# Per-head placement in PSUM for the softmax attention and indexer scores, with the matching reads of probabilities, row sums and bias

A Trainium2 kernel in raw Bass, reviewed for correctness before it was run.

## The reference

~~~python
import math
import jax, jax.numpy as jnp
from jax import lax
import numpy as np
D_MODEL = 1024
BATCH = 1
SEQ = 256
DEPTH = 1
D_MIX = D_MODEL
D_A = D_MIX // 2
D_B = D_MIX - D_A
A_GROUPS = 8
A_GROUP_DIM = D_A // A_GROUPS
CHUNK = 128
B_HEADS = 8
HEAD_DIM = D_B // B_HEADS
DILATED_BRANCHES = ((128, 1), (512, 4), (2048, 16))
ROPE_THETA = 10000.0
D_IN = 2 * D_A + 3 * D_B
N_KEYS = 128
N_EXPERTS = N_KEYS * N_KEYS
PEER_HEADS = 8
PEER_TOPK = 16
D_KEY = 256
PEER_TOKEN_BLOCK = 128
EPS = 1e-6
def rms_norm(x, g):
    xf = x.astype(jnp.float32)
    y = xf * lax.rsqrt(jnp.mean(xf * xf, axis=-1, keepdims=True) + EPS)
    return (y * g.astype(jnp.float32)).astype(x.dtype)
def layer_norm(x, g, b):
    xf = x.astype(jnp.float32)
    mu = jnp.mean(xf, axis=-1, keepdims=True)
    var = jnp.mean(jnp.square(xf - mu), axis=-1, keepdims=True)
    y = (xf - mu) * lax.rsqrt(var + EPS)
    return (y * g.astype(jnp.float32) + b.astype(jnp.float32)).astype(x.dtype)
def rope_tables(seq):
    pos = jnp.arange(seq, dtype=jnp.float32)
    inv = 1.0 / (ROPE_THETA ** (jnp.arange(0, HEAD_DIM, 2, dtype=jnp.float32) / HEAD_DIM))
    ang = pos[:, None] * inv[None, :]
    return jnp.cos(ang)[:, None, :], jnp.sin(ang)[:, None, :]
def apply_rope(t, cos, sin):
    tf = t.astype(jnp.float32)
    t1, t2 = tf[..., :HEAD_DIM // 2], tf[..., HEAD_DIM // 2:]
    return jnp.concatenate([t1 * cos - t2 * sin, t2 * cos + t1 * sin], axis=-1).astype(t.dtype)
def spatial_gating(u, v, ln_g, ln_b, w_s, b_s):
    B, S, _ = u.shape
    v = layer_norm(v, ln_g, ln_b)
    vc = v.reshape(B, S // CHUNK, CHUNK, A_GROUPS, A_GROUP_DIM)
    mixed = jnp.einsum('gpq,bnqgc->bnpgc', w_s, vc) + b_s.T[None, None, :, :, None]
    return u * mixed.reshape(B, S, D_A)
def to_residue(t, d):
    B, S = t.shape[:2]
    t = t.reshape((B, S // d, d) + t.shape[2:])
    t = jnp.swapaxes(t, 1, 2)
    return t.reshape((B * d, S // d) + t.shape[3:])
def from_residue(t, d, B):
    L = t.shape[1]
    t = t.reshape((B, d, L) + t.shape[2:])
    t = jnp.swapaxes(t, 1, 2)
    return t.reshape((B, L * d) + t.shape[3:])
def banded_attention(q, k, v, half_window):
    N, L, H, hd = q.shape
    blk = half_window
    nb = -(-L // blk)
    pad = nb * blk - L
    qb = jnp.pad(q, ((0, 0), (0, pad), (0, 0), (0, 0))).reshape(N, nb, blk, H, hd)
    kp = jnp.pad(k, ((0, 0), (blk, pad + blk), (0, 0), (0, 0))).reshape(N, nb + 2, blk, H, hd)
    vp = jnp.pad(v, ((0, 0), (blk, pad + blk), (0, 0), (0, 0))).reshape(N, nb + 2, blk, H, hd)
    kw = jnp.concatenate([kp[:, :-2], kp[:, 1:-1], kp[:, 2:]], axis=2)
    vw = jnp.concatenate([vp[:, :-2], vp[:, 1:-1], vp[:, 2:]], axis=2)
    s = jnp.einsum('nbqhd,nbkhd->nbhqk', qb, kw).astype(jnp.float32) * (HEAD_DIM ** -0.5)
    blocks = jnp.arange(nb)[:, None] * blk
    qpos = blocks + jnp.arange(blk)[None, :]
    kpos = blocks - blk + jnp.arange(3 * blk)[None, :]
    rel = kpos[:, None, :] - qpos[:, :, None]
    valid = (jnp.abs(rel) <= half_window) & (kpos >= 0)[:, None, :] & (kpos < L)[:, None, :]
    s = jnp.where(valid[None, :, None], s, -jnp.inf)
    m = jnp.max(s, axis=-1, keepdims=True)
    p = jnp.exp(s - m)
    l = jnp.sum(p, axis=-1)
    o = jnp.einsum('nbhqk,nbkhd->nbqhd', p, vw.astype(jnp.float32))
    l_t = jnp.swapaxes(l, 2, 3)
    o = o / l_t[..., None]
    lse = jnp.swapaxes(m[..., 0], 2, 3) + jnp.log(l_t)
    o = o.reshape(N, nb * blk, H, hd)[:, :L]
    lse = lse.reshape(N, nb * blk, H)[:, :L]
    return o, lse
def dilated_attention(q, k, v):
    B = q.shape[0]
    outs, lses = [], []
    for window, dil in DILATED_BRANCHES:
        half_window = window // (2 * dil)
        o, lse = banded_attention(to_residue(q, dil), to_residue(k, dil), to_residue(v, dil), half_window)
        outs.append(from_residue(o, dil, B))
        lses.append(from_residue(lse, dil, B))
    w = jax.nn.softmax(jnp.stack(lses, axis=0), axis=0)
    return jnp.sum(w[..., None] * jnp.stack(outs, axis=0), axis=0)
def peer(xn, w_query, sub_keys, expert_u, expert_v):
    B, S, D = xn.shape
    xt = xn.reshape((B * S) // PEER_TOKEN_BLOCK, PEER_TOKEN_BLOCK, D)
    def block(xb):
        q = (xb @ w_query).reshape(PEER_TOKEN_BLOCK, PEER_HEADS, 2, D_KEY // 2)
        s = jnp.einsum('thpc,pkc->thpk', q, sub_keys).astype(jnp.float32)
        s1, i1 = lax.top_k(s[:, :, 0], PEER_TOPK)
        s2, i2 = lax.top_k(s[:, :, 1], PEER_TOPK)
        cand = (s1[..., :, None] + s2[..., None, :]).reshape(PEER_TOKEN_BLOCK, PEER_HEADS, PEER_TOPK * PEER_TOPK)
        sc, ci = lax.top_k(cand, PEER_TOPK)
        e = (jnp.take_along_axis(i1, ci // PEER_TOPK, axis=-1) * N_KEYS
             + jnp.take_along_axis(i2, ci % PEER_TOPK, axis=-1))
        g = jax.nn.softmax(sc, axis=-1)
        u = expert_u[e]
        act = jax.nn.gelu(jnp.einsum('td,thkd->thk', xb, u).astype(jnp.float32))
        return jnp.einsum('thk,thkd->td', (g * act).astype(xb.dtype), expert_v[e])
    return lax.map(block, xt).reshape(B, S, D)
def first_inputs(seed: int = 0) -> dict:
    key = jax.random.key(seed)
    ks = jax.random.split(key, 17)
    f32 = jnp.float32
    n = lambda k, shape: jax.random.normal(k, shape, dtype=f32)
    return {
        "x": n(ks[0], (BATCH, SEQ, D_MODEL)),
        "norm1_g": 1.0 + 0.02 * n(ks[1], (DEPTH, D_MODEL)),
        "w_in": n(ks[2], (DEPTH, D_MODEL, D_IN)) * D_MODEL ** -0.5,
        "ln_v_g": 1.0 + 0.02 * n(ks[3], (DEPTH, D_A)),
        "ln_v_b": 0.02 * n(ks[4], (DEPTH, D_A)),
        "w_spatial": n(ks[5], (DEPTH, A_GROUPS, CHUNK, CHUNK)) * CHUNK ** -0.5,
        "b_spatial": 0.02 * n(ks[6], (DEPTH, A_GROUPS, CHUNK)),
        "out_norm_a_g": 1.0 + 0.02 * n(ks[7], (DEPTH, D_A)),
        "out_norm_b_g": 1.0 + 0.02 * n(ks[8], (DEPTH, D_B)),
        "w_out": n(ks[9], (DEPTH, D_MIX, D_MODEL)) * D_MIX ** -0.5,
        "norm2_g": 1.0 + 0.02 * n(ks[10], (DEPTH, D_MODEL)),
        "w_query": n(ks[11], (DEPTH, D_MODEL, PEER_HEADS * D_KEY)) * D_MODEL ** -0.5,
        "sub_keys": n(ks[12], (DEPTH, 2, N_KEYS, D_KEY // 2)) * (D_KEY // 2) ** -0.5,
        "expert_u": n(ks[13], (DEPTH, N_EXPERTS, D_MODEL)) * D_MODEL ** -0.5,
        "expert_v": n(ks[14], (DEPTH, N_EXPERTS, D_MODEL)) * PEER_HEADS ** -0.5,
        "final_norm_g": 1.0 + 0.02 * n(ks[15], (D_MODEL,)),
    }
def first_block(x, norm1_g, w_in, ln_v_g, ln_v_b, w_spatial, b_spatial, out_norm_a_g, out_norm_b_g,
              w_out, norm2_g, w_query, sub_keys, expert_u, expert_v, final_norm_g):
    B, S, _ = x.shape
    cos, sin = rope_tables(S)
    for layer in range(DEPTH):
        h = rms_norm(x, norm1_g[layer])
        proj = h @ w_in[layer]
        u_a, v_a, q, k, v = jnp.split(
            proj, [D_A, 2 * D_A, 2 * D_A + D_B, 2 * D_A + 2 * D_B], axis=-1)
        a_out = spatial_gating(jax.nn.gelu(u_a), jax.nn.gelu(v_a), ln_v_g[layer], ln_v_b[layer],
                               w_spatial[layer], b_spatial[layer])
        q = apply_rope(q.reshape(B, S, B_HEADS, HEAD_DIM), cos, sin)
        k = apply_rope(k.reshape(B, S, B_HEADS, HEAD_DIM), cos, sin)
        v = v.reshape(B, S, B_HEADS, HEAD_DIM)
        b_out = dilated_attention(q, k, v).reshape(B, S, D_B).astype(x.dtype)
        mix = jnp.concatenate([rms_norm(a_out, out_norm_a_g[layer]),
                               rms_norm(b_out, out_norm_b_g[layer])], axis=-1)
        x = x + mix @ w_out[layer]
        x = x + peer(rms_norm(x, norm2_g[layer]), w_query[layer], sub_keys[layer],
                     expert_u[layer], expert_v[layer])
    return rms_norm(x, final_norm_g)
DEPTH_2 = 2
CHUNK_2 = 64
QBLOCK = 128
HEAD_DIM_2 = 64
HEADS_A = 8
HEADS_B = 8
WIDTH_A = HEADS_A * HEAD_DIM_2
WIDTH_B = HEADS_B * HEAD_DIM_2
D_MIX_2 = WIDTH_A + WIDTH_B
IDX_HEADS = 8
IDX_DIM = 64
TOPK_MAX = 256
N_BUCKETS = 32
MAX_DISTANCE = 128
ALPHA = (2.0 * DEPTH_2) ** 0.25
DN_BETA = (8.0 * DEPTH_2) ** -0.25
LN_EPS = 1e-5
SPLIT_SIZES = (WIDTH_A, WIDTH_A, WIDTH_A, WIDTH_A,
               WIDTH_B, WIDTH_B, WIDTH_B, WIDTH_B,
               IDX_HEADS * IDX_DIM, IDX_DIM, IDX_HEADS)
N_IN = int(sum(SPLIT_SIZES))
SPLIT_POINTS = tuple(int(v) for v in np.cumsum(SPLIT_SIZES)[:-1])
V_COLS = ((2 * WIDTH_A, 3 * WIDTH_A), (4 * WIDTH_A + 2 * WIDTH_B, 4 * WIDTH_A + 3 * WIDTH_B))
def layer_norm_2(h, g, b):
    hf = h.astype(jnp.float32)
    mu = jnp.mean(hf, axis=-1, keepdims=True)
    var = jnp.mean(jnp.square(hf - mu), axis=-1, keepdims=True)
    out = (hf - mu) * lax.rsqrt(var + LN_EPS) * g.astype(jnp.float32) + b.astype(jnp.float32)
    return out.astype(h.dtype)
def t5_bucket(rel):
    half = N_BUCKETS // 2
    max_exact = half // 2
    ret = jnp.where(rel > 0, half, 0)
    n = jnp.abs(rel)
    nf = jnp.maximum(n, 1).astype(jnp.float32)
    large = max_exact + (jnp.log(nf / max_exact) / math.log(MAX_DISTANCE / max_exact)
                         * (half - max_exact)).astype(jnp.int32)
    large = jnp.minimum(large, half - 1)
    return ret + jnp.where(n < max_exact, n, large)
def to_blocks(a):
    b, s = a.shape[:2]
    a = a.reshape((b, s // QBLOCK, QBLOCK) + a.shape[2:])
    return jnp.moveaxis(a, 1, 0)
def from_blocks(a):
    nblk, b = a.shape[:2]
    a = jnp.moveaxis(a, 0, 1)
    return a.reshape(b, nblk * QBLOCK, -1)
def stick_breaking_attention(q, k, v):
    b, s_len, h, d = q.shape
    scale = 1.0 / math.sqrt(d)
    key_pos = jnp.arange(s_len, dtype=jnp.int32)
    def block(args):
        qb, blk = args
        t = blk * QBLOCK + jnp.arange(QBLOCK, dtype=jnp.int32)
        z = jnp.einsum('bqhd,bshd->bhqs', qb, k).astype(jnp.float32) * scale
        strict = key_pos[None, :] < t[:, None]
        log_rest = jnp.where(strict, jax.nn.log_sigmoid(-z), 0.0)
        tail = lax.cumsum(log_rest, axis=3, reverse=True) - log_rest
        a = jnp.where(strict, jnp.exp(jax.nn.log_sigmoid(z) + tail), 0.0)
        return jnp.einsum('bhqs,bshd->bqhd', a.astype(v.dtype), v)
    nblk = s_len // QBLOCK
    out = lax.map(block, (to_blocks(q), jnp.arange(nblk, dtype=jnp.int32)))
    return from_blocks(out)
def dsa_sparse_attention(q, k, v, q_idx, k_idx, w_idx, rel_bias, topk):
    b, s_len, h, d = q.shape
    scale = 1.0 / math.sqrt(d)
    key_pos = jnp.arange(s_len, dtype=jnp.int32)
    gather = jax.vmap(lambda arr, idx: arr[idx])
    def block(args):
        qb, qib, wib, blk = args
        t = blk * QBLOCK + jnp.arange(QBLOCK, dtype=jnp.int32)
        rel = jax.nn.relu(jnp.einsum('bqhd,bsd->bqhs', qib, k_idx).astype(jnp.float32))
        score = jnp.einsum('bqhs,bqh->bqs', rel, wib.astype(jnp.float32))
        chunk_end = (t // CHUNK_2 + 1) * CHUNK_2
        admissible = key_pos[None, :] < chunk_end[:, None]
        score = jnp.where(admissible[None], score, -jnp.inf)
        vals, idx = lax.top_k(score, topk)
        valid = vals > -jnp.inf
        kg = gather(k, idx)
        vg = gather(v, idx)
        logits = jnp.einsum('bqhd,bqkhd->bqhk', qb, kg).astype(jnp.float32) * scale
        bias = rel_bias[t5_bucket(idx - t[None, :, None])]
        logits = logits + jnp.swapaxes(bias, -1, -2).astype(jnp.float32)
        logits = jnp.where(valid[:, :, None, :], logits, -jnp.inf)
        p = jax.nn.softmax(logits, axis=-1)
        return jnp.einsum('bqhk,bqkhd->bqhd', p.astype(vg.dtype), vg)
    nblk = s_len // QBLOCK
    out = lax.map(block, (to_blocks(q), to_blocks(q_idx), to_blocks(w_idx),
                          jnp.arange(nblk, dtype=jnp.int32)))
    return from_blocks(out)
def hybrid_layer(x, w_in, w_out, ln_g, ln_b, rel_bias, topk):
    b, s_len, _ = x.shape
    proj = jnp.einsum('bsd,dn->bsn', x, w_in)
    qA, kA, vA, gA, qB, kB, vB, gB, qI, kI, wI = jnp.split(proj, SPLIT_POINTS, axis=-1)
    heads = lambda a, hh: a.reshape(b, s_len, hh, HEAD_DIM_2)
    oA = stick_breaking_attention(heads(qA, HEADS_A), heads(kA, HEADS_A), heads(vA, HEADS_A))
    oB = dsa_sparse_attention(heads(qB, HEADS_B), heads(kB, HEADS_B), heads(vB, HEADS_B),
                              qI.reshape(b, s_len, IDX_HEADS, IDX_DIM), kI, wI,
                              rel_bias, topk)
    mix = jnp.concatenate([oA * jax.nn.silu(gA), oB * jax.nn.silu(gB)], axis=-1)
    y = jnp.einsum('bsm,md->bsd', mix, w_out)
    return layer_norm_2(ALPHA * x + y, ln_g, ln_b)
def second_inputs(seed: int = 0) -> dict:
    key = jax.random.key(seed)
    k_x, k_in, k_out, k_g, k_b, k_rb = jax.random.split(key, 6)
    x = jax.random.normal(k_x, (BATCH, SEQ, D_MODEL), jnp.float32)
    col_scale = np.ones((N_IN,), np.float32)
    for lo, hi in V_COLS:
        col_scale[lo:hi] = DN_BETA
    w_in = (jax.random.normal(k_in, (DEPTH_2, D_MODEL, N_IN), jnp.float32)
            * (D_MODEL ** -0.5) * jnp.asarray(col_scale))
    w_out = jax.random.normal(k_out, (DEPTH_2, D_MIX_2, D_MODEL), jnp.float32) * (D_MIX_2 ** -0.5) * DN_BETA
    ln_g = 1.0 + 0.02 * jax.random.normal(k_g, (DEPTH_2, D_MODEL), jnp.float32)
    ln_b = 0.02 * jax.random.normal(k_b, (DEPTH_2, D_MODEL), jnp.float32)
    rel_bias = 0.5 * jax.random.normal(k_rb, (N_BUCKETS, HEADS_B), jnp.float32)
    return {"x": x, "w_in": w_in, "w_out": w_out, "ln_g": ln_g, "ln_b": ln_b,
            "rel_bias": rel_bias}
def second_block(x, w_in, w_out, ln_g, ln_b, rel_bias):
    seq_len = x.shape[1]
    topk = min(TOPK_MAX, seq_len // 4)
    h = x
    for layer in range(DEPTH_2):
        h = hybrid_layer(h, w_in[layer], w_out[layer], ln_g[layer], ln_b[layer], rel_bias, topk)
    return h
def setup_inputs(seed=0):
    out = dict(first_inputs(seed))
    for name, value in second_inputs(seed + 1).items():
        if name != "x":
            out[name + "_2"] = value
    return out
def reference(
    x, norm1_g, w_in, ln_v_g, ln_v_b, w_spatial, b_spatial, out_norm_a_g, out_norm_b_g, w_out,
    norm2_g, w_query, sub_keys, expert_u, expert_v, final_norm_g, w_in_2, w_out_2, ln_g_2,
    ln_b_2, rel_bias_2,
):
    x = first_block(
        x, norm1_g, w_in, ln_v_g, ln_v_b, w_spatial, b_spatial, out_norm_a_g, out_norm_b_g,
        w_out, norm2_g, w_query, sub_keys, expert_u, expert_v, final_norm_g,
    )
    return second_block(
        x, w_in_2, w_out_2, ln_g_2, ln_b_2, rel_bias_2,
    )
_drawn_inputs = setup_inputs
def setup_inputs(seed=0):
    import zlib
    import numpy as np
    out = dict(_drawn_inputs(seed))
    spreads = {}
    factors = {'ln_v_g': 3.63,
     'ln_v_b': 3.498,
     'b_spatial': 3.227,
     'out_norm_a_g': 3.397,
     'out_norm_b_g': 3.49,
     'norm2_g': 3.085,
     'final_norm_g': 2.819,
     'rel_bias_2': 6.848}
    for name, (base, spread) in spreads.items():
        noise = np.random.default_rng([zlib.crc32(name.encode()), seed]).standard_normal(out[name].shape)
        drawn = base * np.exp(spread * noise) if base else spread * noise
        out[name] = __import__('jax').numpy.asarray(drawn.astype(out[name].dtype))
    for name, factor in factors.items():
        out[name] = (out[name] * factor).astype(out[name].dtype)
    return out
~~~

## The kernel before

This version failed with a data race:

~~~text
PsumBankConflict: PSUM bank conflict (core 0): PE WRITE(W4) and the earlier PE WRITE(W4) both use PSUM bank 0, partitions 0-31, and nothing orders them: the earlier instruction is PE instruction #130 and engine PE is only synchronized with PE instructions through #129. PSUM collision: two Tensor Engine matmuls from different row tiles (stationary operands at SBUF partitions 0 and 64, tiling mode 64x128) write the same PSUM bank quadrant (partitions 0-127 and 0-127) without ordering. The PE array runs different row tiles of one tiling mode concurrently; on trn2 this is NRT error 1004 (PSUM_COLLISION) at 4 or more fp32 columns per matmul and silently wrong sums at 1-2 columns. Order the two with a semaphore wait, or put them on different banks. (neuron-cc's scheduler fences such pairs, in a pass concourse does not run; Tile serializes the accesses to each PSUM bank.)
Prior Instruction I-691 :  PE Matmult wait:S[grp_free1]>=4 out=[dt.float32@W4_set:[[2048, 128], [1, 256]]] in=[dt.float32@H_set+16384:[[32768, 64], [1, 256]], dt.float32@H_set+15360:[[32768, 64], [1, 128]]] start_tensor_calc=True stop_tensor_calc=True tile_size=(64, 128) tile_position=(0, 0) 
Current Instruction I-692 :  PE Matmult out=[dt.float32@W4_set+256:[[2048, 128], [1, 256]]] in=[dt.float32@H_set+2113536:[[32768, 64], [1, 256]], dt.float32@H_set+2112512:[[32768, 64], [1, 128]]] start_tensor_calc=True stop_tensor_calc=True tile_size=(64, 128) tile_position=(64, 0) 
~~~

Parts that the change does not touch are left out, as marked.

~~~python
import math
from contextlib import ExitStack
import numpy as np
import concourse.bass as bass
from concourse import mybir
F32 = mybir.dt.float32
U32 = mybir.dt.uint32
ALU = mybir.AluOpType
ACT = mybir.ActivationFunctionType
AX = mybir.AxisListType
P = 128
T = 256
NB = T // P
D = 1024
KC = D // P
HD = 64
NH = 8
NK = 128
TOPK = 16
LAYERS = 2
EPS = 1e-6
LN_EPS = 1e-5
SCALE = HD ** -0.5
ALPHA = (2.0 * LAYERS) ** 0.25
BIG = 1e30
GONE = 3e38
SLOTS = 4
UNIT = 1024
U_AHEAD = 64
IDX_TOPK = 64
N_PICK = IDX_TOPK // 8
BUCKETS = 32
SPAN = 2 * T
TABLE = NH * SPAN
def constants():
    parts = {}
    parts["ident"] = np.eye(P)
    pos = np.arange(T, dtype=np.float32)
    inv = (1.0 / np.float32(10000.0 ** (np.arange(0, HD, 2) / HD)).astype(np.float32)).astype(np.float32)
    ang = pos[:, None] * inv[None, :]
    cos, sin = np.cos(ang), np.sin(ang)
# ... lines 42 to 47 left out
    parts["iota"] = np.tile(np.arange(P), (P, 1))
# ... lines 49 to 63 left out
    for name, a in parts.items():
        where[name] = (at, a.shape[1])
        at += a.shape[1]
    return where, np.concatenate([np.asarray(a, np.float32) for a in parts.values()], 1)
U_IN = 0
U_OUT = U_IN + 20
U_QUERY = U_OUT + 8
U_PEER1 = U_QUERY + 16
U_PEER2 = U_PEER1 + U_AHEAD
U_LAYER = U_PEER2 + 3 * (NK - U_AHEAD)
UNITS_PER_LAYER = 9 * 4 + 1 + 8
G_OUT, G_QUERY, G_LAYER, G_PER_LAYER = 5, 7, 11, 12
def units_through(g):
    if g < G_OUT:
        return U_IN + 4 * (g + 1)
    if g < G_QUERY:
        return U_OUT + 4 * (g - G_OUT + 1)
    if g < G_LAYER:
        return U_QUERY + 4 * (g - G_QUERY + 1)
    layer, j = divmod(g - G_LAYER, G_PER_LAYER)
    return U_LAYER + layer * UNITS_PER_LAYER + (4 if j == 0 else 4 * j + 1)
def program(nc, x, consts, cols, rows, wsT, bsT, skT, w_in, w_out, w_query, exp_u, exp_v, w2, w2_ki, w2_wi, w_out2,
            lng2, rel_bias, scratch, skewed, out):
    where, _ = constants()
    with ExitStack() as ctx:
        sb = lambda name, shape, dt=F32: ctx.enter_context(nc.sbuf_tensor(name, shape, dt))
        psum = lambda name, shape: ctx.enter_context(nc.psum_tensor(name, shape, F32))
        sem = lambda name: ctx.enter_context(nc.semaphore(name))
        cst = sb("cst", [P, sum(n for _, n in where.values())])
        const = lambda name: cst[:, where[name][0]:where[name][0] + where[name][1]]
        ident, iota, suffix, ones = const("ident"), const("iota"), const("suffix"), const("ones")
        cos = const("cos").rearrange("p (b c) -> p b c", b=NB)
        sin = const("sin").rearrange("p (b c) -> p b c", b=NB)
        dilated = const("dilated").rearrange("p (b c) -> p b c", b=NB)
        admit = const("admit").rearrange("p (b c) -> p b c", b=NB)
        X = sb("X", [P, NB, D])
        XT2 = sb("XT2", [P, KC, T])
        gain = sb("gain", [P, 3, KC])
        bias_s = sb("bias_s", [P, NH])
        keysT = sb("keysT", [P, 2, NK])
        w_idx = sb("w_idx", [P, LAYERS, KC, NH])
        relb = sb("relb", [P, NH])
        relrow = sb("relrow", [P, SPAN])
# ... lines 107 to 110 left out
        lsum = sb("lsum", [P, NH])
        rsum = sb("rsum", [P, NH])
        V16 = sb("V16", [P, NB, 2 * NH, TOPK])
        IX = sb("IX", [P, NB, 2 * NH, TOPK], U32)
        IXF = sb("IXF", [P, NB, 2 * NH, TOPK])
        SC = sb("SC", [P, NB, NH, TOPK])
        CI = sb("CI", [P, NB, NH, TOPK], U32)
        CH = sb("CH", [P, 2, NB, NH, TOPK], U32)
        CF = sb("CF", [P, 2, NB, NH, TOPK])
        PICK = sb("PICK", [P, 3, NB, P])
        PICKT = sb("PICKT", [P, 3, T])
        gs = sb("gs", [P, NB, 2, NH])
        HOT = sb("HOT", [P, 2, 8, P])
        TG = sb("TG", [P, 2, T])
        WI = sb("WI", [P, NB, NH])
        zeros = sb("zeros", [P, P])
        m8 = sb("m8", [P, 8])
        H = sb("H", [P, NK, T])
# ... lines 129 to 135 left out
        XN = place(2048).rearrange("p (b d) -> p b d", b=NB)
        HT = place(2048).rearrange("p (c t) -> p c t", c=KC)
        SM = place(2048).rearrange("p (h s) -> p h s", h=NH)
        PT = place(2048).rearrange("p (h k t) -> p h k t", h=NH, k=NB)
        MIX = place(2048).rearrange("p (b d) -> p b d", b=NB)
        shared_end = at[0]
        UA = place(1024).rearrange("p (b d) -> p b d", b=NB)
        VA = place(1024).rearrange("p (b d) -> p b d", b=NB)
        VV = place(1024).rearrange("p (b d) -> p b d", b=NB)
        QK = place(2048).rearrange("p (b d) -> p b d", b=NB)
        QKT = place(2048).rearrange("p (c t) -> p c t", c=KC)
        WST = place(1024).rearrange("p (g q) -> p g q", g=NH)
        LV = place(1024)
        LVG, LVB = LV[:, 0:512], LV[:, 512:1024]
        ROT = place(1024).rearrange("p (n d) -> p n d", n=2)
        at[0] = U_AHEAD * T
        QT = place(4096).rearrange("p (n t) -> p n t", n=2 * NH)
        SS = place(4096).rearrange("p (b n k) -> p b n k", b=NB, n=2 * NH)
        WK = place(4096).rearrange("p (b n k) -> p b n k", b=NB, n=2 * NH)
        CAND = place(4096).rearrange("p (b h k) -> p b h k", b=NB, h=NH)
        EQ = SS.rearrange("p b n k -> p b (n k)")
        CWK = QT.rearrange("p n t -> p (n t)").rearrange("p (b h k) -> p b h k", b=NB, h=NH)
        at[0] = shared_end
        FT = [place(1024).rearrange("p (c t) -> p c t", c=4) for _ in range(5)]
        QIT, QAT, KAT, QBT, KBT = FT
        KIT = place(256)
        TM = [place(1024).rearrange("p (b d) -> p b d", b=NB) for _ in range(4)]
        VAT, GAT, VBT, GBT = TM
        Z = place(3072).rearrange("p (h q) -> p h q", h=NH)
        SP_ = place(3072).rearrange("p (h q) -> p h q", h=NH)
        EA = place(3072).rearrange("p (h q) -> p h q", h=NH)
        BT = place(3072).rearrange("p (h c) -> p h c", h=NH)
        BM = XN.rearrange("p b d -> p (b d)").rearrange("p (h s) -> p h s", h=NH)
        SCO = place(768).rearrange("p (n s) -> p n s", n=3)
        FG = SM.rearrange("p h s -> p (h s)")[:, 0:D]
        LNG = XT2[:, 0:4, :].rearrange("p c t -> p (c t)")
        LNB = XT2[:, 4:8, :].rearrange("p c t -> p (c t)")
        YT = BT.rearrange("p h c -> p (h c)")[:, 0:2048].rearrange("p (c t) -> p c t", c=KC)
# ... lines 174 to 253 left out
        def _(pool):
# ... lines 255 to 269 left out
            pool.wait_ge(y_added, NB)
            pool.dma_start(BT, bass.AP(skewed.tensor, T - P - 1, [[TABLE, P], [SPAN, NH], [1, 3 * P]])).then_inc(bias_in, 16)
            pool.dma_start(FG, rows[:, 1024:2048]).then_inc(ln_in, 16)
            for layer in range(LAYERS):
# ... lines 274 to 279 left out
        def _(pe):
            unit = [0]
            grp = [0]
            def used(ins):
                ins.then_inc(unit_used, 1)
                unit[0] += 1
            def arrived():
                u = unit[0]
                pe.wait_ge(slot_in[u % SLOTS], 16 * (u // SLOTS + 1))
                return ring[:, u % SLOTS, :]
            def begin_group():
                g = grp[0]
                if g >= 2:
                    pe.wait_ge(grp_free[g % 2], 2 * (g // 2))
                return 2 * (g % 2)
            def end_group():
                grp[0] += 1
            def group_rows(src):
                b0 = begin_group()
                for j in range(4):
                    w = arrived().rearrange("p (k n) -> p k n", k=2)
                    for kk in range(2):
                        k = 2 * j + kk
                        for tb in range(NB):
                            last = pe.matmul(A4[:, b0 + tb, :], src[:, k, tb * P:(tb + 1) * P], w[:, kk, :],
                                             start=k == 0, stop=k == KC - 1)
                    used(last)
# ... lines 307 to 310 left out
                    w = arrived().rearrange("p (k n) -> p k n", k=2)
                    for kk in range(2):
                        k = 2 * j + kk
                        for m in range(4):
                            last = pe.matmul(A8[:, 2 * b0 + m, :], w[:, kk, m * P:(m + 1) * P], src[:, k, :],
                                             start=k == 0 and m % 2 == 0, stop=k == KC - 1 and m % 2 == 1,
                                             skip_group_check=True)
                    used(last)
                end_group()
            def transpose_pass(n, src):
                if n:
                    pe.wait_ge(tr_act, 4 * n)
                    pe.wait_ge(tr_dve, 4 * n)
                for c in range(KC):
                    for tb in range(NB):
                        last = pe.transpose(W8[:, c, tb * P:(tb + 1) * P], src[:, tb, c * P:(c + 1) * P], ident)
                    if c % 2:
                        last.then_inc(tr_done, 1)
            def attention(r, tb, q, k, v):
                for h in range(NH):
                    lo = HD * (h % 2)
                    last = pe.matmul(W8[:, h, :], q[lo:lo + HD, h // 2, tb * P:(tb + 1) * P],
                                     k[lo:lo + HD, h // 2, :], start=True, stop=True)
                last.then_inc(att_scores, 1)
                pe.wait_ge(att_exp, r + 1)
                for h in range(NH):
                    for kb in range(NB):
                        last = pe.transpose(W8[:, h, kb * P:(kb + 1) * P], SM[:, h, kb * P:(kb + 1) * P], ident)
                last.then_inc(att_pT, 1)
                pe.wait_ge(att_ptA, r + 1)
                pe.wait_ge(att_ptD, r + 1)
                if r:
                    pe.wait_ge(att_out, r)
                for h in range(NH):
                    for kb in range(NB):
                        last = pe.matmul(A4[:, 3, h * HD:(h + 1) * HD], PT[:, h, kb, :],
                                         v[:, kb, h * HD:(h + 1) * HD], start=kb == 0, stop=kb == NB - 1)
                last.then_inc(att_pv, 1)
            pe.wait_ge(small_in[0], 16)
            pe.wait_ge(late_in, 48)
            pe.matmul(A4[0:NH, 3, :], relb[0:BUCKETS, :], const("bucket")[0:BUCKETS, :], start=True, stop=True)\
                .then_inc(rel_done, 1)
            pe.wait_ge(rows_ready, NB)
            transpose_pass(0, XN)
            pe.wait_ge(tr_act, 4)
            pe.wait_ge(tr_dve, 4)
            for g in range(5):
                if g == 1:
                    pe.wait_ge(rel_out, 1)
                group_rows(HT)
            pe.wait_ge(wst_in, 16)
            pe.wait_ge(grp_free[0], 2 * 3)
            for tb in range(NB):
                pe.wait_ge(vn_ready, tb + 1)
                for g in range(NH):
                    last = pe.matmul(A4[:, tb, g * HD:(g + 1) * HD], WST[:, g, :], VA[:, tb, g * HD:(g + 1) * HD],
                                     start=True, stop=True)
                last.then_inc(spat_done, 1)
# ... lines 369 to 462 left out
            for layer in range(LAYERS):
# ... lines 464 to 492 left out
                for half in range(2):
# ... lines 494 to 496 left out
                    for hh in range(4):
                        h = 4 * half + hh
                        lo = HD * (h % 2)
                        pe.matmul(W4[:, hh, 0:T], KAT[lo:lo + HD, h // 2, 0:P], QAT[lo:lo + HD, h // 2, :],
                                  start=True, stop=True)
                        last = pe.matmul(W4[:, hh, T:T + P], KAT[lo:lo + HD, h // 2, P:T], QAT[lo:lo + HD, h // 2, P:T],
                                         start=True, stop=True)
                    last.then_inc(z_done, 1)
# ... lines 505 to 509 left out
                        last = pe.matmul(W4[:, hh, T:T + P], suffix, SP_[:, h, T:T + P], start=True, stop=True)
                    last.then_inc(tail_done, 1)
                pe.wait_ge(stick_exp, 2 * (layer + 1))
                if layer:
                    pe.wait_ge(att_out, NB * (layer + 1))
                for h in range(NH):
                    c = slice(h * HD, (h + 1) * HD)
                    pe.matmul(A4[:, 0, c], EA[:, h, 0:P], VAT[:, 0, c], start=True, stop=True)
                for h in range(NH):
                    c = slice(h * HD, (h + 1) * HD)
                    pe.matmul(A4[:, 1, c], EA[:, h, P:T], VAT[:, 0, c], start=True, stop=False)
                    last = pe.matmul(A4[:, 1, c], EA[:, h, T:T + P], VAT[:, 1, c], start=False, stop=True)
                last.then_inc(stick_done, 1)
                pe.wait_ge(tail_sub, 2 * (layer + 1))
                for tb in range(NB):
                    r = NB * (layer + 1) + tb
                    if tb:
                        pe.wait_ge(att_ptA, r)
                        pe.wait_ge(att_ptD, r)
                    for h in range(NH):
                        lo = HD * (h % 2)
                        last = pe.matmul(W8[:, h, :], QIT[lo:lo + HD, h // 2, tb * P:(tb + 1) * P], KIT[lo:lo + HD, :],
                                         start=True, stop=True)
                    last.then_inc(idx_done, 1)
                    pe.wait_ge(idx_relu, NB * layer + tb + 1)
                    attention(r, tb, QBT, KBT, VBT)
                pe.wait_ge(mix_ready, 2 * NB * (layer + 1))
                pe.wait_ge(att_ptA, NB * (layer + 2))
                pe.wait_ge(att_ptD, NB * (layer + 2))
                transpose_pass(5 + 2 * layer, MIX)
                pe.wait_ge(tr_act, 4 * (6 + 2 * layer))
                pe.wait_ge(tr_dve, 4 * (6 + 2 * layer))
                for g in range(2):
                    group_rows(HT)
        @block.scalar
        def _(act):
            steps = [0]
            squares = [0]
            def step(ins):
                ins.then_inc(act_step, 1)
                steps[0] += 1
                act.wait_ge(act_step, steps[0])
            def rms(tb, src, junk, width, slot):
# ... lines 553 to 555 left out
                act.activation(stat[:, tb, slot + 2:slot + 3], stat[:, tb, slot + 1:slot + 2], ACT.Sqrt)\
                    .then_inc(sqrt_done, 1)
            def transpose_out(n, dst, g):
                for c in range(KC // 2):
                    act.wait_ge(tr_done, KC // 2 * n + c // 2 + 1)
                    scale = 1.0 if g is None else gain[:, g, c:c + 1]
                    act.activation(dst[:, c, :], W8[:, c, :], ACT.Copy, scale=scale).then_inc(tr_act, 1)
            def attention(r):
                act.wait_ge(att_max, r + 1)
                for h in range(NH):
                    last = act.activation(SM[:, h, :], SM[:, h, :], ACT.Exp, bias=nmax[:, h:h + 1],
                                          accum_out=lsum[:, h:h + 1])
                last.then_inc(att_exp, 1)
                act.wait_ge(att_pT, r + 1)
                if r:
                    act.wait_ge(att_pv, r)
                act.activation(PT[:, 0:4, :, :].rearrange("p h k t -> p (h k t)"), W4[:, 0:2, :].rearrange("p a b -> p (a b)"),
                               ACT.Copy).then_inc(att_ptA, 1)
            act.wait_ge(x_in, 16)
            for tb in range(NB):
                rms(tb, X[:, tb, :], XN[:, tb, :], D, 0)
            act.wait_ge(rel_done, 1)
            act.activation(relrow[0:NH, :], A4[0:NH, 3, :], ACT.Copy).then_inc(rel_out, 1)
            act.wait_ge(small_in[1], 16)
            transpose_out(0, HT, 0)
            for g, dst in enumerate((UA, VA)):
                act.wait_ge(unit_used, units_through(g))
                for tb in range(NB):
                    act.activation(dst[:, tb, :], A4[:, 2 * g + tb, :], ACT.Gelu_apprx_tanh).then_inc(grp_free[g], 1)
            for tb in range(NB):
                act.wait_ge(sq_done, tb + 1)
                act.activation(stat[:, tb, 5:6], stat[:, tb, 4:5], ACT.Sqrt).then_inc(sqrt_done, 1)
            act.wait_ge(unit_used, units_through(4))
            for tb in range(NB):
                act.activation(VV[:, tb, :], A4[:, tb, :], ACT.Copy).then_inc(grp_free[0], 1)
            transpose_out(1, QKT, None)
            for tb in range(NB):
# ... lines 593 to 641 left out
            for layer in range(LAYERS):
                g0 = G_LAYER + G_PER_LAYER * layer
                transpose_out(4 + 2 * layer, HT, None)
                def out_cols(g, dst):
                    act.wait_ge(unit_used, units_through(g))
                    act.activation(dst[:, 0:2, :], A8[:, 4 * (g % 2):4 * (g % 2) + 2, :], ACT.Copy)\
                        .then_inc(grp_free[g % 2], 1)
                out_cols(g0, QIT)
                act.wait_ge(unit_used, units_through(g0 + 1))
                act.activation(KIT, A4[:, 2 * ((g0 + 1) % 2), 0:T], ACT.Copy).then_inc(grp_free[(g0 + 1) % 2], 1)
                out_cols(g0 + 2, QAT)
                out_cols(g0 + 3, KAT)
                for g, dst, f in ((g0 + 4, VAT, ACT.Copy), (g0 + 5, GAT, ACT.Silu)):
                    act.wait_ge(unit_used, units_through(g))
                    for tb in range(NB):
                        act.activation(dst[:, tb, :], A4[:, 2 * (g % 2) + tb, :], f).then_inc(grp_free[g % 2], 1)
                out_cols(g0 + 6, QBT)
                out_cols(g0 + 7, KBT)
                for g, dst, f in ((g0 + 8, VBT, ACT.Copy), (g0 + 9, GBT, ACT.Silu)):
                    act.wait_ge(unit_used, units_through(g))
                    for tb in range(NB):
                        act.activation(dst[:, tb, :], A4[:, 2 * (g % 2) + tb, :], f).then_inc(grp_free[g % 2], 1)
                for half in range(2):
                    n = 2 * layer + half
# ... lines 666 to 674 left out
                for tb in range(NB):
                    r = NB * (layer + 1) + tb
                    act.wait_ge(idx_done, NB * layer + tb + 1)
                    act.wait_ge(att_pT, r)
                    act.activation(SM[:, :, :], W8[:, :, :], ACT.Relu).then_inc(idx_relu, 1)
                    attention(r)
                transpose_out(5 + 2 * layer, HT, None)
# ... lines 682 to 685 left out
        def _(dve):
            steps = [0]
            roots = [0]
            def step(ins):
                ins.then_inc(dve_step, 1)
                steps[0] += 1
                dve.wait_ge(dve_step, steps[0])
            def inverse_root(tb, slot):
                roots[0] += 1
                dve.wait_ge(sqrt_done, roots[0])
                step(dve.reciprocal(stat[:, tb, slot + 3:slot + 4], stat[:, tb, slot + 2:slot + 3]))
                return stat[:, tb, slot + 3:slot + 4]
            def transpose_out(n, dst, g):
                for c in range(KC // 2, KC):
                    dve.wait_ge(tr_done, KC // 2 * n + c // 2 + 1)
                    if g is None:
                        ins = dve.tensor_copy(dst[:, c, :], W8[:, c, :])
                    else:
                        ins = dve.tensor_scalar(dst[:, c, :], W8[:, c, :], gain[:, g, c:c + 1], None, ALU.mult)
                    ins.then_inc(tr_dve, 1)
            def attention(r, bias, dst):
                dve.wait_ge(att_scores, r + 1)
                if r:
                    dve.wait_ge(att_pT, r)
                step(dve.scalar_tensor_tensor(out=SM[:, :, :], in0=W8[:, :, :], scalar=SCALE, in1=bias,
                                              op0=ALU.mult, op1=ALU.add))
                dve.tensor_reduce(nmax[:, :], SM[:, :, :], AX.X, ALU.max, negate=True).then_inc(att_max, 1)
                dve.wait_ge(att_exp, r + 1)
                step(dve.reciprocal(rsum[:, :], lsum[:, :]))
                dve.wait_ge(att_pT, r + 1)
                if r:
                    dve.wait_ge(att_pv, r)
                dve.tensor_copy(PT[:, 4:8, :, :].rearrange("p h k t -> p (h k t)"), W4[:, 2:4, :].rearrange("p a b -> p (a b)"))\
                    .then_inc(att_ptD, 1)
                dve.wait_ge(att_pv, r + 1)
                ins = dve.tensor_tensor(dst.rearrange("p (h c) -> p h c", h=NH), A4[:, 3, :].rearrange("p (h c) -> p h c", h=NH),
                                        rsum[:, :].unsqueeze(2).broadcast_to([P, NH, HD]), ALU.mult)
                ins.then_inc(att_out, 1)
            for tb in range(NB):
                r = inverse_root(tb, 0)
                dve.tensor_scalar(XN[:, tb, :], X[:, tb, :], r, None, ALU.mult).then_inc(rows_ready, 1)
            dve.wait_ge(small_in[1], 16)
            transpose_out(0, HT, 0)
            dve.wait_ge(small_in[2], 16)
            dve.wait_ge(grp_free[1], 2)
            for tb in range(NB):
                step(dve.bn_stats(bn[:, tb, 0, :], VA[:, tb, :]))
                step(dve.bn_aggr(stat[:, tb, 8:10], bn[:, tb, 0, :]))
                dve.tensor_scalar(stat[:, tb, 4:5], stat[:, tb, 9:10], EPS, None, ALU.add).then_inc(sq_done, 1)
            for tb in range(NB):
                roots[0] += 1
                dve.wait_ge(sqrt_done, roots[0])
                step(dve.reciprocal(stat[:, tb, 10:11], stat[:, tb, 5:6]))
                step(dve.tensor_scalar(VA[:, tb, :], VA[:, tb, :], stat[:, tb, 8:9], stat[:, tb, 10:11],
                                       ALU.subtract, ALU.mult))
                step(dve.tensor_tensor(VA[:, tb, :], VA[:, tb, :], LVG, ALU.mult))
                dve.tensor_tensor(VA[:, tb, :], VA[:, tb, :], LVB, ALU.add).then_inc(vn_ready, 1)
            dve.wait_ge(small_in[0], 16)
            for g in (2, 3):
                dve.wait_ge(unit_used, units_through(g))
                for tb in range(NB):
                    src = A4[:, 2 * (g % 2) + tb, :].rearrange("p (h e c) -> p h e c", h=NH, e=2)
                    turned = ROT[:, 1, 0:512].rearrange("p (h e c) -> p h e c", h=NH, e=2)
                    straight = ROT[:, 0, 0:512].rearrange("p (h e c) -> p h e c", h=NH, e=2)
                    c4 = cos[:, tb, :].rearrange("p (e c) -> p e c", e=2).unsqueeze(1).broadcast_to([P, NH, 2, 32])
                    s4 = sin[:, tb, :].rearrange("p (e c) -> p e c", e=2)
                    dve.tensor_tensor(turned[:, :, 0, :], src[:, :, 1, :], s4[:, 0, :].unsqueeze(1).broadcast_to([P, NH, 32]), ALU.mult)
                    dve.tensor_tensor(turned[:, :, 1, :], src[:, :, 0, :], s4[:, 1, :].unsqueeze(1).broadcast_to([P, NH, 32]), ALU.mult)
                    ins = dve.tensor_tensor(straight, src, c4, ALU.mult)
                    ins.then_inc(grp_free[g % 2], 1)
                    dve.wait_ge(grp_free[g % 2], 2 * (g // 2) + tb + 1)
                    out_ = QK[:, tb, (g - 2) * 512:(g - 1) * 512]
                    ins = dve.tensor_tensor(out_, ROT[:, 0, 0:512], ROT[:, 1, 0:512], ALU.add)
                    if g == 3:
                        ins.then_inc(rows_ready, 1)
                        dve.wait_ge(rows_ready, NB + tb + 1)
                    else:
                        step(ins)
            dve.wait_ge(small_in[3], 16)
            for tb in range(NB):
                dve.wait_ge(spat_done, tb + 1)
                ins = dve.tensor_tensor(VA[:, tb, :].rearrange("p (g c) -> p g c", g=NH),
                                        A4[:, tb, :].rearrange("p (g c) -> p g c", g=NH),
                                        bias_s[:, :].unsqueeze(2).broadcast_to([P, NH, HD]), ALU.add)
                ins.then_inc(spat_free, 1)
                dve.wait_ge(spat_free, tb + 1)
                dve.tensor_tensor(VA[:, tb, :], VA[:, tb, :], UA[:, tb, :], ALU.mult).then_inc(a_ready, 1)
            transpose_out(1, QKT, None)
            dve.wait_ge(a_ready, NB)
# ... lines 775 to 780 left out
            for tb in range(NB):
                r = inverse_root(tb, 6)
                dve.tensor_scalar(MIX[:, tb, 512:1024], UA[:, tb, :], r, None, ALU.mult).then_inc(rows_ready, 1)
            transpose_out(2, HT, 2)
            for g in (G_OUT, G_OUT + 1):
                dve.wait_ge(unit_used, units_through(g))
                c = slice((g - G_OUT) * 512, (g - G_OUT + 1) * 512)
                for tb in range(NB):
                    ins = dve.tensor_tensor(X[:, tb, c], X[:, tb, c], A4[:, 2 * (g % 2) + tb, :], ALU.add)
                    ins.then_inc(grp_free[g % 2], 1)
            dve.wait_ge(grp_free[G_OUT % 2], 2 * (G_OUT // 2 + 1))
            dve.wait_ge(grp_free[(G_OUT + 1) % 2], 2 * ((G_OUT + 1) // 2 + 1))
            dve.nop().then_inc(kept, NB)
            for tb in range(NB):
                r = inverse_root(tb, 0)
                dve.tensor_scalar(XN[:, tb, :], X[:, tb, :], r, None, ALU.mult).then_inc(rows_ready, 1)
            transpose_out(3, XT2, 1)
            for n in range(4):
# ... lines 799 to 822 left out
            for tb in range(NB):
# ... lines 824 to 832 left out
                dve.tensor_tensor(PICK[:, 2, tb, :].rearrange("p (h k) -> p h k", h=NH), SC[:, tb, :, :],
                                  SC[:, tb, :, 0:1].broadcast_to([P, NH, TOPK]), ALU.subtract).then_inc(gmax_ready, 1)
                dve.tensor_scalar(CH[:, 0, tb, :, :], CI[:, tb, :, :], 4, None, ALU.logical_shift_right)
                step(dve.tensor_scalar(CH[:, 1, tb, :, :], CI[:, tb, :, :], TOPK - 1, None, ALU.bitwise_and))
# ... lines 837 to 881 left out
            with dve.Fori(0, (NK - U_AHEAD) // 2) as i:
                for s in range(2):
                    dve.wait_ge(tg_ready, 2 * i + (s + 3))
                    h = H[:, bass.ds(2 * i + (U_AHEAD + s), 1), :].rearrange("p a t -> p (a t)")
                    dve.tensor_tensor(h, h, TG[:, s, :], ALU.mult).then_inc(h_final, 1)
            dve.wait_ge(y_done, 1)
            dve.tensor_copy(YT[:, :, :], A8[:, :, :]).then_inc(y_out, 1)
            dve.wait_ge(y_back, 1)
            for tb in range(NB):
                dve.tensor_tensor(X[:, tb, :], X[:, tb, :], W4[:, 2 * tb:2 * tb + 2, :].rearrange("p a b -> p (a b)"), ALU.add)\
                    .then_inc(y_added, 1)
            dve.wait_ge(y_added, NB)
            dve.nop().then_inc(kept, NB)
            dve.wait_ge(ln_in, 32)
            for tb in range(NB):
                r = inverse_root(tb, 0)
                step(dve.tensor_scalar(X[:, tb, :], X[:, tb, :], r, None, ALU.mult))
                dve.tensor_tensor(X[:, tb, :], X[:, tb, :], FG, ALU.mult).then_inc(rows_ready, 1)
            dve.wait_ge(bias_in, 16)
            for layer in range(LAYERS):
                g0 = G_LAYER + G_PER_LAYER * layer
                transpose_out(4 + 2 * layer, HT, None)
                def out_cols(g, dst):
                    dve.wait_ge(unit_used, units_through(g))
                    dve.tensor_copy(dst[:, 2:4, :], A8[:, 4 * (g % 2) + 2:4 * (g % 2) + 4, :]).then_inc(grp_free[g % 2], 1)
                out_cols(g0, QIT)
                dve.wait_ge(unit_used, units_through(g0 + 1))
                dve.tensor_copy(WI[:, :, :], A4[:, 2 * ((g0 + 1) % 2) + 1, 0:NB * NH].rearrange("p (b h) -> p b h", b=NB))\
                    .then_inc(grp_free[(g0 + 1) % 2], 1)
                out_cols(g0 + 2, QAT)
# ... lines 912 to 914 left out
                for half in range(2):
                    n = 2 * layer + half
                    hs = slice(4 * half, 4 * half + 4)
                    dve.wait_ge(z_done, n + 1)
                    dve.scalar_tensor_tensor(out=Z[:, hs, :], in0=W4[:, :, 0:3 * P], scalar=SCALE,
                                             in1=const("strict").unsqueeze(1).broadcast_to([P, 4, 3 * P]),
                                             op0=ALU.mult, op1=ALU.add).then_inc(z_ready, 1)
                    dve.wait_ge(z_abs, n + 1)
                    dve.scalar_tensor_tensor(out=SP_[:, hs, :], in0=Z[:, hs, :], scalar=0.0, in1=EA[:, hs, :],
                                             op0=ALU.max, op1=ALU.add).then_inc(sp_ready, 1)
                    dve.wait_ge(tail_done, n + 1)
                    dve.tensor_tensor(Z[:, hs, :], Z[:, hs, :], W4[:, :, 0:3 * P], ALU.subtract).then_inc(tail_sub, 1)
                dve.wait_ge(stick_done, layer + 1)
                dve.wait_ge(grp_free[(g0 + 5) % 2], 2 * ((g0 + 5) // 2 + 1))
                if layer:
                    dve.wait_ge(tr_done, KC // 2 * (4 + 2 * layer))
                for tb in range(NB):
                    dve.tensor_tensor(MIX[:, tb, 0:512], A4[:, tb, :], GAT[:, tb, :], ALU.mult).then_inc(mix_ready, 1)
                for tb in range(NB):
                    n = NB * layer + tb
                    dve.wait_ge(idx_relu, n + 1)
                    cur = 0
                    step(dve.scalar_tensor_tensor(out=SCO[:, 0, :], in0=SM[:, 0, :], scalar=WI[:, tb, 0:1],
                                                  in1=admit[:, tb, :], op0=ALU.mult, op1=ALU.add))
                    for h in range(1, NH):
                        step(dve.scalar_tensor_tensor(out=SCO[:, h % 2, :], in0=SM[:, h, :], scalar=WI[:, tb, h:h + 1],
                                                      in1=SCO[:, (h - 1) % 2, :], op0=ALU.mult, op1=ALU.add))
                    for k in range(N_PICK):
                        src, dst = SCO[:, (k + 1) % 2, :], SCO[:, k % 2, :]
                        step(dve.max(m8[:, :], src))
                        step(dve.match_replace(dst, m8[:, :], src, -GONE))
                    step(dve.tensor_scalar(SCO[:, 2, :], SCO[:, (N_PICK - 1) % 2, :], -GONE / 2, -BIG, ALU.is_gt, ALU.mult))
                    step(dve.tensor_tensor(BM, BT[:, :, P * (1 - tb):P * (1 - tb) + T],
                                           SCO[:, 2, :].unsqueeze(1).broadcast_to([P, NH, T]), ALU.add))
                    r = NB * (layer + 1) + tb
                    attention(r, BM, MIX[:, tb, 512:1024])
                    dve.wait_ge(att_out, r + 1)
                    dve.wait_ge(grp_free[(g0 + 9) % 2], 2 * ((g0 + 9) // 2 + 1))
                    dve.tensor_tensor(MIX[:, tb, 512:1024], MIX[:, tb, 512:1024], GBT[:, tb, :], ALU.mult)\
                        .then_inc(mix_ready, 1)
                transpose_out(5 + 2 * layer, HT, None)
                for g in (g0 + 10, g0 + 11):
                    dve.wait_ge(unit_used, units_through(g))
                    c = slice((g - g0 - 10) * 512, (g - g0 - 9) * 512)
                    for tb in range(NB):
                        dve.scalar_tensor_tensor(out=X[:, tb, c], in0=X[:, tb, c], scalar=ALPHA,
                                                 in1=A4[:, 2 * (g % 2) + tb, :], op0=ALU.mult, op1=ALU.add)\
                            .then_inc(grp_free[g % 2], 1)
                for g in (g0 + 10, g0 + 11):
                    dve.wait_ge(grp_free[g % 2], 2 * (g // 2 + 1))
                for tb in range(NB):
                    for c in range(2):
                        last = dve.bn_stats(bn[:, tb, c, :], X[:, tb, c * 512:(c + 1) * 512])
                    step(last)
                    step(dve.bn_aggr(stat[:, tb, 8:10], bn[:, tb, :, :].rearrange("p a b -> p (a b)")))
                    dve.tensor_scalar(stat[:, tb, 4:5], stat[:, tb, 9:10], LN_EPS, None, ALU.add).then_inc(sq_done, 1)
                dve.wait_ge(ln_in, 16 * (layer + 2))
                for tb in range(NB):
# ... lines 973 to 975 left out
                    step(dve.tensor_scalar(X[:, tb, :], X[:, tb, :], stat[:, tb, 8:9], stat[:, tb, 10:11],
                                           ALU.subtract, ALU.mult))
                    step(dve.tensor_tensor(X[:, tb, :], X[:, tb, :], LNG, ALU.mult))
                    dve.tensor_tensor(X[:, tb, :], X[:, tb, :], LNB, ALU.add).then_inc(layer_x, 1)
def _groups(w, n):
    return w.reshape(4, 2, P, n, 512).transpose(3, 0, 2, 1, 4).reshape(n, 4, P, UNIT)
def kernel(**inputs):
    import numpy as _np
# ... lines 984 to 990 left out
    host = {
        "x": a["x"],
        "consts": constants()[1],
        "cols": _np.concatenate([columns(a["norm1_g"][0]), columns(a["norm2_g"][0]),
                                 columns(_np.concatenate([a["out_norm_a_g"][0], a["out_norm_b_g"][0]]))], 1),
        "rows": _np.broadcast_to(_np.concatenate([a["ln_v_g"][0], a["ln_v_b"][0], a["final_norm_g"]]), (P, 2048)),
        "wsT": a["w_spatial"][0].transpose(2, 0, 1).reshape(P, NH * P),
        "bsT": a["b_spatial"][0].T,
# ... lines 999 to 1014 left out
    for name, v in host.items():
        arrays[name] = _np.ascontiguousarray(v)
        args[name] = nc.dram_tensor(name, v.shape, _mybir.dt.from_np(v.dtype), kind="ExternalInput").ap()
    scratch = nc.dram_tensor("scratch", (NH, SPAN), _mybir.dt.float32, kind="Internal").ap()
    skewed = nc.dram_tensor("skewed", (P, TABLE + 1), _mybir.dt.float32, kind="Internal").ap()
    out = nc.dram_tensor("out", (1, T, D), _mybir.dt.float32, kind="ExternalOutput").ap()
# ... lines 1021 to 1024 left out
~~~

## The change

Heads are stored two to a 128-partition chunk, so even heads contract over SBUF partitions 0-63 and odd heads over 64-127. Those two row tiles must not write one PSUM bank without ordering. `seat(h)` puts the even heads in slots 0-3 of `W8` (banks 0-1) and the odd heads in slots 4-7 (banks 2-3), so every bank sees one row tile. The softmax stages stay in seat order; the PV product, the row-sum scaling, the indexer's weighted sum and the bias sum translate between seat and head.

~~~diff
--- before.py
+++ after.py
@@ -81,8 +81,10 @@
     if g < G_LAYER:
         return U_QUERY + 4 * (g - G_QUERY + 1)
     layer, j = divmod(g - G_LAYER, G_PER_LAYER)
     return U_LAYER + layer * UNITS_PER_LAYER + (4 if j == 0 else 4 * j + 1)
+def seat(h):
+    return (h % 2) * (NH // 2) + h // 2
 def program(nc, x, consts, cols, rows, wsT, bsT, skT, w_in, w_out, w_query, exp_u, exp_v, w2, w2_ki, w2_wi, w_out2,
             lng2, rel_bias, scratch, skewed, out):
     where, _ = constants()
     with ExitStack() as ctx:
@@ -328,9 +330,9 @@
                         last.then_inc(tr_done, 1)
             def attention(r, tb, q, k, v):
                 for h in range(NH):
                     lo = HD * (h % 2)
-                    last = pe.matmul(W8[:, h, :], q[lo:lo + HD, h // 2, tb * P:(tb + 1) * P],
+                    last = pe.matmul(W8[:, seat(h), :], q[lo:lo + HD, h // 2, tb * P:(tb + 1) * P],
                                      k[lo:lo + HD, h // 2, :], start=True, stop=True)
                 last.then_inc(att_scores, 1)
                 pe.wait_ge(att_exp, r + 1)
                 for h in range(NH):
@@ -342,9 +344,9 @@
                 if r:
                     pe.wait_ge(att_out, r)
                 for h in range(NH):
                     for kb in range(NB):
-                        last = pe.matmul(A4[:, 3, h * HD:(h + 1) * HD], PT[:, h, kb, :],
+                        last = pe.matmul(A4[:, 3, h * HD:(h + 1) * HD], PT[:, seat(h), kb, :],
                                          v[:, kb, h * HD:(h + 1) * HD], start=kb == 0, stop=kb == NB - 1)
                 last.then_inc(att_pv, 1)
             pe.wait_ge(small_in[0], 16)
             pe.wait_ge(late_in, 48)
@@ -527,9 +529,9 @@
                         pe.wait_ge(att_ptA, r)
                         pe.wait_ge(att_ptD, r)
                     for h in range(NH):
                         lo = HD * (h % 2)
-                        last = pe.matmul(W8[:, h, :], QIT[lo:lo + HD, h // 2, tb * P:(tb + 1) * P], KIT[lo:lo + HD, :],
+                        last = pe.matmul(W8[:, seat(h), :], QIT[lo:lo + HD, h // 2, tb * P:(tb + 1) * P], KIT[lo:lo + HD, :],
                                          start=True, stop=True)
                     last.then_inc(idx_done, 1)
                     pe.wait_ge(idx_relu, NB * layer + tb + 1)
                     attention(r, tb, QBT, KBT, VBT)
@@ -717,10 +719,12 @@
                     dve.wait_ge(att_pv, r)
                 dve.tensor_copy(PT[:, 4:8, :, :].rearrange("p h k t -> p (h k t)"), W4[:, 2:4, :].rearrange("p a b -> p (a b)"))\
                     .then_inc(att_ptD, 1)
                 dve.wait_ge(att_pv, r + 1)
-                ins = dve.tensor_tensor(dst.rearrange("p (h c) -> p h c", h=NH), A4[:, 3, :].rearrange("p (h c) -> p h c", h=NH),
-                                        rsum[:, :].unsqueeze(2).broadcast_to([P, NH, HD]), ALU.mult)
+                by_head = "p (m e c) -> p m e c"
+                ins = dve.tensor_tensor(dst.rearrange(by_head, e=2, c=HD), A4[:, 3, :].rearrange(by_head, e=2, c=HD),
+                                        rsum[:, :].rearrange("p (e m) -> p m e", e=2).unsqueeze(3)
+                                        .broadcast_to([P, NH // 2, 2, HD]), ALU.mult)
                 ins.then_inc(att_out, 1)
             for tb in range(NB):
                 r = inverse_root(tb, 0)
                 dve.tensor_scalar(XN[:, tb, :], X[:, tb, :], r, None, ALU.mult).then_inc(rows_ready, 1)
@@ -933,20 +937,23 @@
                 for tb in range(NB):
                     n = NB * layer + tb
                     dve.wait_ge(idx_relu, n + 1)
                     cur = 0
-                    step(dve.scalar_tensor_tensor(out=SCO[:, 0, :], in0=SM[:, 0, :], scalar=WI[:, tb, 0:1],
+                    step(dve.scalar_tensor_tensor(out=SCO[:, 0, :], in0=SM[:, seat(0), :], scalar=WI[:, tb, 0:1],
                                                   in1=admit[:, tb, :], op0=ALU.mult, op1=ALU.add))
                     for h in range(1, NH):
-                        step(dve.scalar_tensor_tensor(out=SCO[:, h % 2, :], in0=SM[:, h, :], scalar=WI[:, tb, h:h + 1],
+                        step(dve.scalar_tensor_tensor(out=SCO[:, h % 2, :], in0=SM[:, seat(h), :], scalar=WI[:, tb, h:h + 1],
                                                       in1=SCO[:, (h - 1) % 2, :], op0=ALU.mult, op1=ALU.add))
                     for k in range(N_PICK):
                         src, dst = SCO[:, (k + 1) % 2, :], SCO[:, k % 2, :]
                         step(dve.max(m8[:, :], src))
                         step(dve.match_replace(dst, m8[:, :], src, -GONE))
                     step(dve.tensor_scalar(SCO[:, 2, :], SCO[:, (N_PICK - 1) % 2, :], -GONE / 2, -BIG, ALU.is_gt, ALU.mult))
-                    step(dve.tensor_tensor(BM, BT[:, :, P * (1 - tb):P * (1 - tb) + T],
-                                           SCO[:, 2, :].unsqueeze(1).broadcast_to([P, NH, T]), ALU.add))
+                    for e in range(2):
+                        window = BT[:, e::2, P * (1 - tb):P * (1 - tb) + T]
+                        last = dve.tensor_tensor(BM[:, seat(e):seat(e) + NH // 2, :], window,
+                                                 SCO[:, 2, :].unsqueeze(1).broadcast_to([P, NH // 2, T]), ALU.add)
+                    step(last)
                     r = NB * (layer + 1) + tb
                     attention(r, BM, MIX[:, tb, 512:1024])
                     dve.wait_ge(att_out, r + 1)
                     dve.wait_ge(grp_free[(g0 + 9) % 2], 2 * ((g0 + 9) // 2 + 1))
~~~

## The check

The check is the build for the chip, then a run in the instruction-level simulator with its race detector on. The run must end, and the outputs must be finite and agree with the reference within bounds. The ways it can end:

A. it passes
B. a data race: two accesses to the same memory (SBUF, PSUM or DRAM) that nothing orders, a PSUM bank conflict among them
C. a semaphore race: a wait that different increments can meet, or an increment or clear that is not ordered with a wait and can change what the wait sees
D. deadlock or hang: instructions wait on each other for ever, whether the build finds the cycle, the simulator stops, or the run times out
E. NaN or inf turns up in an output or on the way
F. wrong values: finite, but they differ from the reference by more than the check allows
G. a read of memory that was never written or still holds another tile's data, or an access out of bounds
H. the build refuses the kernel: no space, an operand or instruction that the hardware rules do not allow, or a check of the builder such as low-precision accumulation
I. the chip stops the program with an error

## The review, before the run

**Bank conflict being repaired.** `seat(h) = (h % 2) * 4 + h // 2` maps heads 0..7 to 0,4,1,5,2,6,3,7. `W8` has two 256-column slots per bank. Bank 0 therefore holds heads 0 and 2, bank 1 heads 4 and 6, bank 2 heads 1 and 3, and bank 3 heads 5 and 7. Each bank has one value of `lo`. The indexer matmuls use the same mapping.

**Other K=64 matmuls.** The stick-breaking scores write `W4[:, hh, 0:T]` and `W4[:, hh, T:T + P]` for one head, so both use one `lo` in one bank. Heads `hh` and `4 + hh` have the same parity. Visible transposes, PV, suffix and projection matmuls use all 128 rows.

**Order around `W8`.**
- Indexer to scores: `pe.wait_ge(idx_relu, ...)`.
- Scores to transposes: `pe.wait_ge(att_exp, r + 1)`.
- Transposes to the next writer: `att_ptA` and `att_ptD`.
- Tail matmuls to the indexer: `pe.wait_ge(tail_sub, 2 * (layer + 1))`.
- The change adds no semaphore and moves no increment, apart from the BM pair below.

**Seat order through the softmax.** DVE writes `SM[:, :, :]` from `W8` slot by slot. `nmax`, `lsum` and `rsum` are indexed by slot. The transposes go slot to slot, and the PT copies keep slot order (ACT 0:4, DVE 4:8). PV reads `PT[:, seat(h), kb, :]` into head columns `h * HD`, which is correct.

**Row-sum scaling.** Column (2m+e)·64+c of `dst` and `A4[:, 3, :]` becomes index (m, e, c). `rsum` viewed as `"p (e m) -> p m e"` gives element e·4+m, which equals `seat(2m+e)`. The broadcast operand has steps 1, 4, 0 over 4, 2, 64. That is three free dimensions, which fits the three 3-D patterns of tensor_tensor given by the Trainium skill's page on DVE scalar operands and state. Only one input is in PSUM. `rsum` was waited for through `step`.

**Indexer sum.** `SM[:, seat(h), :]` is paired with `WI[:, tb, h:h + 1]`, so slot and head agree. `WI` is ordered by the DVE's wait on `grp_free[(g0 + 5) % 2]` for 18, the same parity as group g0+1.

**Bias.** For e = 0 and 1, `BT[:, e::2, ...]` selects heads e, e+2, e+4, e+6 into BM slots 4e..4e+3. `attention` reads BM in slot order. Assuming the hidden first-block call passes only the `dilated` mask, its bias is the same for all heads and needs no permutation.

The two BM writes have one `step(last)`. The rotary code already issues three tensor_tensors and waits only on the last, and the earlier run got past that code without a race report. The previous trip's BM read was itself stepped.

**SM and PT reuse.** ACT's Relu waits for `att_pT >= r`. PT rewrites wait for `att_pv`. The permutation covers all eight slots, so nothing is left unwritten.

**PSUM write bits.** Two heads share a bank with `start=True`, but each is a single matmul, so a later clear of the bits loses nothing. PV groups run one after another within bank 3.

**Counts per layer.** `mix_ready` rises by 4, matching `2 * NB * (layer + 1)`. `att_out` rises by 2. Groups use 4+1+10·4 = 45 units, matching `UNITS_PER_LAYER`. The A4 banks 0, 1 and 3 written by the PV products are freed by ACT before its stick-breaking exponentials, which PE awaits through `stick_exp`.

**Numerics.** Arithmetic per head is unchanged; only slots move. The top-64 always has at least 64 admissible keys.

**Least trust.** The failing run stopped right after PE instruction #130, so PEER and both layers after it are not shown to have run clean; parts are hidden. A late race or a top-k choice flipped by rounding could appear there. In the edited lines, the stepped slice `e::2` is the only unfamiliar form. It selects four elements for both values of e.

Chances: A 0.69, B 0.12, C 0.03, D 0.03, E 0.02, F 0.06, G 0.02, H 0.03, I 0.00.

Forecast: A.

## The result

The version passed the check.

## Why

**The fault it removes.** The earlier report names `W4_set` and `W4_set+256` in bank 0, with stationary operands at partitions 0 and 64. Those addresses fit slots 0 and 1 of `W8` under the old `W8[:, h, :]`, that is heads 0 and 1.

`seat(h)` sends heads 0..7 to slots 0, 4, 1, 5, 2, 6, 3, 7. With two 256-column slots to a bank, the banks hold heads 0 and 2, 4 and 6, 1 and 3, 5 and 7. Each bank therefore sees one `lo` among the softmax attention's score matmuls. The indexer writes through the same `seat(h)`, so it keeps the same parity per bank. `pe.wait_ge(idx_relu, NB * layer + tb + 1)` stands between it and the next scores.

The stick-breaking scores use bank `hh` for head `4 * half + hh`. Its parity is that of `hh` in both halves, and these lines needed no change. Banks 1 and 2 get the other row tile there than under `seat`, and `pe.wait_ge(tail_sub, 2 * (layer + 1))` stands between these scores and the indexer. Had the indexer line kept `h`, it would have put both row tiles in one bank again (not run).

**Slot order through the softmax.** `SM`, `nmax`, `lsum`, `rsum`, the transposes and both `PT` copies use the slot as index. The loop variable `h` in the transposes is simply a slot on both sides. Head order returns at `PT[:, seat(h), kb, :]`, which meets `v[:, kb, h * HD:(h + 1) * HD]`. With `PT[:, h, kb, :]` left in place, heads 1 to 6 would have used another head's probabilities: finite but wrong values (not run). Heads 0 and 7 would not have shown it, since `seat` leaves them where they are.

**Row sums.** The output column is (2m+e)·64+c. `"p (e m) -> p m e"` makes element (m, e) read `rsum` at 4e+m, which is `seat(2m+e)`. Writing `(m e)` there would have divided heads 1 to 6 by the wrong sums (not run).

**Indexer and bias.** `SM[:, seat(h), :]` meets `WI[:, tb, h:h + 1]`. For the bias, `BT[:, e::2, ...]` gives heads e, e+2, e+4, e+6. They land in slots 4e to 4e+3 through `BM[:, seat(e):seat(e) + NH // 2, :]`. The `dilated` view has only axes p, b and c, so it has no head axis to permute; the first block's attention call itself is left out.

**The two bias writes.** They fill disjoint halves of `BM`, and only the second goes through `step(last)`. Both precede the read in `attention` on the same engine, and the detector accepted this. The rotary code has the same shape: two writes to `turned`, then a wait on a third instruction.

**Counts.** No wait value changes. The new lines add no semaphore, and `step(last)` still adds one `dve_step` per trip.

**What decides.** The earlier run stopped at the conflict. This run reached the end, with outputs within bounds and no race. It does not isolate each edit, since no version with one of them missing was run. It does not say how much numerical margin remained, and it does not expose the ordering in the omitted lines.

## On a chip

The simulator accepted different row tiles writing different banks with no wait between them, and the Trainium skill's PSUM page limits the ban to row tiles sharing a bank (AWS's tiling guide as quoted there), so the layout should carry over; no chip run is shown. The simulator's pass also leaves open whether the chip's own `Exp`, `Silu` and `Gelu_apprx_tanh` results could flip a close top-k choice; nothing shown settles that.

## The review in hindsight

The review was right. Two steps decided it. One was writing out all eight values of `seat` and assigning them to banks, which showed one `lo` per bank. The other was following slot order until it turned back into head order at PV, `rsum`, `WI` and `BT`.

It also checked the other printed K=64 matmuls, the stick-breaking scores, and ruled out the same conflict there.

There are two small flaws. It gives the `WI` wait as 18, which is the value for layer 0 only. In layer 1, g0 is 23 and the wait is 2 · (28 // 2 + 1) = 30; the argument holds there too, because groups g0+1 and g0+5 are both even. It also left the first block's bias as an assumption, although the printed `dilated` view has no head axis and so answers most of the question.

Its remaining doubt about later parts was fair, since the earlier run had not reached them.

## What to carry to other kernels

When matmuls with half-height operands alternate between SBUF partitions 0 and 64, list for every PSUM bank which row tiles write it, and do so for every loop with that shape, not only the one the tool named. When slots are permuted to cure this, follow the new order through each statistic, copy and bias until it returns to the old one, and check each crossing with the index formula. A permutation that fixes the first and last head must be tested on a middle one.
